# A change to a kernel

A Trainium2 kernel in raw Bass. Each change is traced through the code before it is run; then its result is given, and at the end why.

## The inputs

From the reference program:

~~~python
D_MODEL = 1024
BATCH = 1
SEQ = 512
DEPTH = 1
SSM_WIDTH = D_MODEL // 2
SSM_GROUP = 16
SSM_GROUPS = SSM_WIDTH // SSM_GROUP
SSM_STATE = 64
DT_MIN = 1e-3
DT_MAX = 1e-1
N_HEADS = 8
HEAD_DIM = 64
ATTN_WIDTH = N_HEADS * HEAD_DIM
IDX_HEADS = 8
IDX_DIM = 64
TOPK_KEYS = 256
Q_BLOCK = 128
N_EXPERTS = 32
TOP_K = 4
D_FF = D_MODEL
SWIGLU_LIMIT = 7.0
SWIGLU_ALPHA = 1.702
MOE_BLOCK = 128
N_BRANCHES = 2
LN_EPS = 1e-5
DEEPNORM_ALPHA = (2 * DEPTH) ** 0.25
DEEPNORM_BETA = (8 * DEPTH) ** -0.25
IN_SIZES = (SSM_WIDTH, ATTN_WIDTH, ATTN_WIDTH, ATTN_WIDTH, IDX_HEADS * IDX_DIM, IDX_DIM, IDX_HEADS, N_BRANCHES * D_MODEL)
IN_WIDTH = SSM_WIDTH + 3 * ATTN_WIDTH + IDX_HEADS * IDX_DIM + IDX_DIM + IDX_HEADS + N_BRANCHES * D_MODEL
kernel_name = "hybrid_s5_dsa_moe_deepnorm"
_drawn_inputs = setup_inputs
def setup_inputs(seed: int = 0) -> dict:
    key = jax.random.key(seed)
    ks = jax.random.split(key, 26)
    f32 = jnp.float32
    def nrm(k, shape, scale):
        return scale * jax.random.normal(k, shape, f32)
    nl, d = DEPTH, D_MODEL
    n_idx = jnp.arange(SSM_STATE, dtype=f32)
    g_shape = (nl, SSM_GROUPS, SSM_STATE)
    return {
        "x": nrm(ks[0], (BATCH, SEQ, d), 1.0),
        "ln_in_g": 1.0 + nrm(ks[1], (d,), 0.02),
        "ln_in_b": nrm(ks[2], (d,), 0.02),
        "w_in": nrm(ks[3], (nl, d, IN_WIDTH), d ** -0.5),
        "b_gate": nrm(ks[4], (nl, N_BRANCHES * d), 0.02),
        "lam_re": -0.5 + nrm(ks[5], g_shape, 0.01),
        "lam_im": math.pi * n_idx + nrm(ks[6], g_shape, 0.01),
        "log_dt": jax.random.uniform(ks[7], (nl, SSM_GROUPS), f32, math.log(DT_MIN), math.log(DT_MAX)),
        "b_re": nrm(ks[8], (nl, SSM_GROUPS, SSM_STATE, SSM_GROUP), (2 * SSM_GROUP) ** -0.5),
        "b_im": nrm(ks[9], (nl, SSM_GROUPS, SSM_STATE, SSM_GROUP), (2 * SSM_GROUP) ** -0.5),
        "c_re": nrm(ks[10], (nl, SSM_GROUPS, SSM_GROUP, SSM_STATE), 0.5),
        "c_im": nrm(ks[11], (nl, SSM_GROUPS, SSM_GROUP, SSM_STATE), 0.5),
        "d_skip": nrm(ks[12], (nl, SSM_GROUPS, SSM_GROUP), 1.0),
        "w_glu": nrm(ks[13], (nl, SSM_WIDTH, 2 * d), SSM_WIDTH ** -0.5),
        "w_attn_proj": nrm(ks[14], (nl, ATTN_WIDTH, d), ATTN_WIDTH ** -0.5),
        "w_o": nrm(ks[15], (nl, d, d), DEEPNORM_BETA * d ** -0.5),
        "ln1_g": 1.0 + nrm(ks[16], (nl, d), 0.02),
        "ln1_b": nrm(ks[17], (nl, d), 0.02),
        "w_router": nrm(ks[18], (nl, d, N_EXPERTS), d ** -0.5),
        "b_router": nrm(ks[19], (nl, N_EXPERTS), 0.01),
        "w_up": nrm(ks[20], (nl, N_EXPERTS, d, 2 * D_FF), d ** -0.5),
        "b_up": nrm(ks[21], (nl, N_EXPERTS, 2 * D_FF), 0.02),
        "w_down": nrm(ks[22], (nl, N_EXPERTS, D_FF, d), DEEPNORM_BETA * D_FF ** -0.5),
        "b_down": nrm(ks[23], (nl, N_EXPERTS, d), 0.02),
        "ln2_g": 1.0 + nrm(ks[24], (nl, d), 0.02),
        "ln2_b": nrm(ks[25], (nl, d), 0.02),
    }
def setup_inputs(seed=0):
    import zlib
    import numpy as np
    out = dict(_drawn_inputs(seed))
    spreads = {}
    factors = {'b_gate': 24.376,
     'lam_re': 64.0,
     'b_router': 3.365,
     'b_up': 8.0,
     'b_down': 6.424,
     'ln2_g': 8.141,
     'ln2_b': 8.007,
     'b_re': 3.373,
     'b_im': 2.874,
     'c_re': 3.028,
     'c_im': 3.312}
    for name, (base, spread) in spreads.items():
        noise = np.random.default_rng([zlib.crc32(name.encode()), seed]).standard_normal(out[name].shape)
        drawn = base * np.exp(spread * noise) if base else spread * noise
        out[name] = jnp.asarray(drawn.astype(out[name].dtype))
    for name, factor in factors.items():
        out[name] = (out[name] * factor).astype(out[name].dtype)
    return out
~~~

## The kernel

This version passes the check below. Parts that the changes do not touch are left out, as marked.

~~~python
from contextlib import ExitStack
import concourse.bass as bass
from concourse import mybir
ACT = mybir.ActivationFunctionType
ALU = mybir.AluOpType
AXL = mybir.AxisListType
F32 = mybir.dt.float32
F32R = mybir.dt.float32r
BF16 = mybir.dt.bfloat16
I32 = mybir.dt.int32
U32 = mybir.dt.uint32
P = 128
SEQ = 512
DM = 1024
TT = SEQ // P
KD = DM // P
SSM = 512
GROUP = 16
STATES = 64
SJ = SSM // GROUP * STATES // P
HEADS = 8
HD = 64
NSEL = min(256, SEQ // 4)
NE = 32
TOPK = 4
DFF = 1024
BLK = 96
NB = NE + SEQ * TOPK // BLK + 1
# ... lines 29 to 59 left out
        self.engine, self.sem, self.n, self.base = engine, sem, 0, None
# ... lines 61 to 64 left out
def build(nc, a, out):
# ... lines 66 to 76 left out
    with ExitStack() as ctx:
        def sb(name, shape, dt=F32):
            return ctx.enter_context(nc.sbuf_tensor(name, shape, dt))
        def sem(name):
            return ctx.enter_context(nc.semaphore(name))
# ... lines 82 to 88 left out
        craw = ring[:, 4, 0:1024].rearrange("p (r q n) -> p r q n", r=2, q=4)
        bT = ring[:, 4, 1024:2048].rearrange("p (r q n) -> p r q n", r=2, q=4)
        small = ring[:, 4, 2048:2048 + KD * NSMALL].rearrange("p (k n) -> p k n", k=KD)
        cblk = ring[:, 5, 0:1536].rearrange("p (r j c) -> p r j c", r=3, j=SJ)
# ... lines 93 to 97 left out
        qiT = sb("qiT", [P, 4, SEQ])
        kiT = sb("kiT", [P, SEQ])
        wi = sb("wi", [P, TT, HEADS])
        far = sb("far", [P, TT, SEQ])
        ident = sb("ident", [P, P])
        tcol = sb("tcol", [P, SEQ])
        qpos = sb("qpos", [P, TT])
        gb = sb("gb", [P, 2, DM])
# ... lines 106 to 112 left out
        mvx = sb("mvx", [P, TT, 2])
        rsx = sb("rsx", [P, TT, 2])
        eps = sb("eps", [P, 1])
        half_pi = sb("half_pi", [P, 1])
        stats = sb("stats", [P, 2, 6])
        mv = sb("mv", [P, 2])
        rstd = sb("rstd", [P, 2])
        spw = sb("spw", [P, 24, SJ])
        tcol_i = far[:, 3, :].bitcast(I32)
        braw = far[:, 0:2, 0:SJ * GROUP].rearrange("p r (j c) -> p r j c", c=GROUP)
        bblk = far[:, 2:4, :].rearrange("p r (j c) -> p r j c", c=2 * GROUP)
# ... lines 124 to 128 left out
        part_lo = sb("part_lo", [P, SEQ])
# ... lines 130 to 150 left out
        before = sb("before", [P, P], BF16)
# ... lines 152 to 162 left out
        slot_now = sb("slot_now", [BLK, 1], I32)
        tok_now = sb("tok_now", [BLK, 1], I32)
# ... lines 165 to 170 stand in the diff
        etab = sb("etab", [1, NB + 1])
        bias3 = sb("bias3", [96, 2 * DFF], BF16)
# ... lines 173 to 176 left out
        xcmp = far[0:1, 0:2, :].rearrange("o a b -> o (a b)")[:, 0:BTAIL * NE].rearrange("o (b e) -> o b e", e=NE)
# ... lines 178 to 181 left out
        hT1 = far[:, 2:4, :].rearrange("p a t -> p (a t)").rearrange("p (k t) -> p k t", k=KD)
# ... lines 183 to 198 left out
        a_hi, a_lo = (over(f"a_{q}", [P, KD, BLK], F32R, at_v, 4096 * r) for r, q in enumerate(("hi", "lo")))
        act_s = far[0:BLK, 0:2, :]
# ... lines 201 to 206 stand in the diff
        s_par = [sem(f"params{i}_loaded") for i in range(4)]
        s_small = sem("small_loaded")
# ... lines 209 to 212 left out
        s_uhi, s_ulo, s_gluhi, s_glulo = (sem(x) for x in ("u_upper", "u_lower", "glu_weights_upper",
                                                           "glu_weights_lower"))
# ... lines 215 to 221 stand in the diff
        s_lnT, s_hT = sem("xhat_transposed"), sem("hT_ready")
        s_hrow = sem("h_rows_ready")
        s_tile, s_tile_a, s_tile_v = sem("tile_done"), sem("tile_taken_by_scalar"), sem("tile_taken_by_vector")
        s_dt, s_sc = sem("dt_ready"), sem("sincos_ready")
        s_th, s_prod = sem("theta_ready"), sem("phase_products_ready")
        s_bb, s_bbT, s_bT = sem("b_blocks_ready"), sem("b_transposed"), sem("bT_ready")
        s_cT, s_cblk, s_tau = sem("c_transposed"), sem("c_blocks_ready"), sem("turns_ready")
        s_ph, s_trig, s_phfree = sem("phase_ready"), sem("trig_ready"), sem("phase_used")
        s_bu, s_bufree = sem("bu_done"), sem("bu_taken")
        s_st, s_stfree = sem("states_ready"), sem("states_used")
        s_yfree, s_gelu = sem("y_taken"), sem("gelu_done")
        s_dot, s_relu, s_relufree = sem("dots_done"), sem("relu_ready"), sem("relu_used")
        s_masked, s_far0 = sem("scores_masked"), sem("first_tile_distances")
# ... lines 235 to 251 left out
        s_gat, s_tnow, s_rnow = sem("rows_gathered"), sem("tokens_picked"), sem("rows_picked")
# ... lines 253 to 258 left out
        s_ysb, s_yout = sem("y_ready"), sem("pool_adds_done")
        s_yld = [sem(f"y_loaded{t}") for t in range(TT)]
        s_gts, s_grow, s_ggat = sem("gates_ready"), sem("gate_rows_written"), sem("gates_gathered")
# ... lines 262 to 267 stand in the diff
        FRONT += [("glu", 0), ("glu", 1), ("att", 0), ("wo", 0), ("wo", 1)]
        NFRONT = len(FRONT)
# ... lines 270 to 277 left out
        taken, na, nv = [], 0, 0
        for _, _, who in tiles:
            na, nv = na + (who == "a"), nv + (who == "v")
            taken.append((s_tile_a, na) if who == "a" else (s_tile_v, nv))
        first_tile = {}
        for n, (kind, _, _) in enumerate(tiles):
            first_tile.setdefault(kind, n)
        tiles_upto = [4, 8, 14, 18, 22, 26, 30, 34, 38, 46, 54, 62]
        def gates_after(i):
            return {3: 1, HEADS - 1: 3}.get(i % HEADS, 0)
# ... lines 288 to 292 left out
                count += 32 if FRONT[c][0] == "glu" else 16
            engine.wait_ge(s_w[n % 2], count)
# ... lines 295 to 300 stand in the diff
        def part_no(t, c):
            return t * PARTS + AHEAD + c
# ... lines 303 to 311 left out
        def _(sp):
            for t in range(TT):
                sp.dma_start(h[:, t, :], x_v[:, t, :]).then_inc(s_x[t], 16)
            def chunk(n):
# ... lines 316 to 330 left out
                else:
                    src = w_o[:, :, 512 * c:512 * c + 512] if kind == "wo" else w_in[:, :, c:c + 512]
                    sp.dma_start(dst.rearrange("p (k n) -> p k n", k=KD), src).then_inc(s_w[n % 2], 16)
# ... lines 334 to 336 left out
            for r, nm in enumerate(("c_re", "c_im")):
                src = a[nm][0].rearrange("(q g) c n -> (g c) q n", q=4)
                for dup in range(2):
                    sp.dma_start(craw[:, r, :, 64 * dup:64 * dup + 64], src).then_inc(s_par[2], 16)
            sp.dma_start(small, w_in[:, :, C_KI:C_KI + 72]).then_inc(s_small, 16)
            for n in range(1, NFRONT):
                chunk(n)
                if n == 3:
                    sp.wait_ge(s_tile, first_tile["wi"] + 1)
                    sp.dma_start(kiT[64:128, :], kiT[0:64, :]).then_inc(s_kdup, 16)
                if n == 8:
                    sp.wait_ge(s_stfree, SJ // 4)
                    for r, nm in enumerate(("ln_in_g", "ln_in_b")):
                        sp.dma_start(gb[:, r, :], a[nm].partition_broadcast(P)).then_inc(s_gb1, 16)
# ... lines 351 to 357 left out
            def up(t, c, e, p):
                src = a["w_up"][0, bass.ds(e, 1), P * p:P * p + P, :].rearrange("o p n -> p (o n)")
                sp.dma_start(raw_of(c), src).then_inc(s_raw[(AHEAD + c) % NRAW], 16)
            def down(t, c, e, p):
                src = a["w_down"][0, bass.ds(e, 1), 2 * P * p:2 * P * p + 2 * P, :].rearrange("o (p k) n -> p (o k n)", k=2)
                sp.dma_start(raw_of(c), src).then_inc(s_raw[(AHEAD + c) % NRAW], 16)
# ... lines 364 to 371 left out
            final = sp.value_load(etab_i[0:1, NB:NB + 1], min_val=NE - 1, max_val=NB - 2)
            sp.wait_ge(s_gat, 16)
            with sp.Fori(0, final) as i:
# ... lines 375 to 382 left out
            now = sp.value_load(etab_i[0:1, bass.ds(final, 1)], min_val=0, max_val=NE - 1)
            for c in range(4):
                sp.wait_ge(s_lo, part_no(final, c) - NRAW + 1)
# ... lines 386 to 392 stand in the diff
                sp.wait_ge(s_oln, t + 1)
# ... lines 394 to 396 left out
        def _(pool):
            step = Steps(pool, s_g)
            g = nc.gpsimd
            step(g.memset(ident[:, :], 0.0))
            g.affine_select(out=ident[:, :], in_=ident[:, :], compare_op=ALU.not_equal, fill=1.0, base=0,
                            pattern=[[-1, P]], channel_multiplier=1).then_inc(s_const, 1)
# ... lines 403 to 408 stand in the diff
                tau = spw[:, 20, j:j + 1]
                f, r = phase[:, j % 4, :], whole
                lo = rest[j % 2]
                step(g.tensor_scalar(r, tcol[:, :], tau, ROUND, ALU.mult, ALU.add))
                step(g.tensor_scalar(r, r, ROUND, None, ALU.subtract))
                pool.wait_ge(s_prod, 2 * j + 2)
                step(g.tensor_tensor(f, f, r, ALU.subtract))
                step(g.tensor_tensor(f, f, lo, ALU.add))
# ... lines 417 to 423 left out
            g.dma_start(first_list.rearrange("(p b) o -> p (b o)", p=BLK), empty[:, 0:NE]).then_inc(s_yout, 16)
# ... lines 425 to 430 left out
            pool.wait_ge(s_far0, 1)
# ... lines 432 to 439 left out
            for m in range(16):
# ... lines 441 to 447 left out
                g.tensor_tensor(glu_part(wg_lo[:, slot].rearrange("p (k r) n -> p k r n", r=2), m), w,
                                wglu_hi[:, m % 8], ALU.subtract).then_inc(s_glulo, 1)
# ... lines 450 to 452 left out
            for t in range(TT):
                step(g.tensor_tensor(h[:, t, :], h[:, t, :], gb[:, 0, :], ALU.mult))
                g.tensor_tensor(h[:, t, :], h[:, t, :], gb[:, 1, :], ALU.add).then_inc(s_hrow, 1)
# ... lines 456 to 464 left out
            g.tensor_tensor(braw_b, braw_b, brem, ALU.subtract).then_inc(s_bs, 1)
            pool.wait_ge(s_bs, 1)
            pool.wait_ge(s_bc, 2)
            g.tensor_tensor(braw_b[third, :], braw_b[third, :], brem[third, :], ALU.subtract).then_inc(s_bs, 1)
# ... lines 469 to 479 left out
            zero, last_tok, last_row = (pool.alloc_register(x) for x in ("nothing", "last_token", "last_gate"))
            pool.reg_mov(zero, 0)
            def gather(i):
                pool.wait_ge(s_tnow, i + 1)
                pool.reg_add(last_tok, zero, SEQ - 1)
                g.indirect_dma_start(xg[:, :], None, h1_rows,
                                     bass.IndirectOffsetOnAxis(ap=tok_now[:, 0:1], axis=0),
                                     bounds_check=last_tok, oob_is_err=False).then_inc(s_gat, 16)
            def gates_in(i):
                pool.wait_ge(s_rnow, i + 1)
# ... lines 490 to 493 left out
            def rows_out(i):
                pool.wait_ge(s_ysb, i * 2 + 3)
                pool.reg_add(last_tok, zero, SEQ - 1)
                g.indirect_dma_start(sum_rows, bass.IndirectOffsetOnAxis(ap=tok_out[:, 0:1], axis=0),
                                     ysb.rearrange("p a b -> p (a b)"), None, bounds_check=last_tok,
                                     oob_is_err=False, compute_op=ALU.add).then_inc(s_yout, 16)
            pool.wait_ge(s_yout, 16)
# ... lines 501 to 511 left out
            final = pool.value_load(etab_i[0:1, NB:NB + 1], min_val=NE - 1, max_val=NB - 2)
# ... lines 513 to 520 left out
            def blk(i, place=None):
# ... lines 522 to 526 left out
                rows_out(i)
# ... lines 528 to 530 left out
            pool.wait_ge(s_scat_m, 16 * MORE_TILES * TOPK)
            g.dma_start(slots[:, NE:], more_list.rearrange("(p b) o -> p (b o)", p=BLK)).then_inc(s_slots_m, 16)
# ... lines 533 to 540 stand in the diff
            s = nc.scalar
            step = Steps(act, s_a)
            for row, src in ((0, a["lam_re"][0].rearrange("(j w) n -> j (w n)", w=2)),
                             (SJ, a["lam_im"][0].rearrange("(j w) n -> j (w n)", w=2)),
# ... lines 545 to 548 left out
                act.dma_start(ptin[row:row + src.shape[0], :], src).then_inc(s_ptl, 16)
            act.dma_start(ldt[2 * SJ:3 * SJ, :], a["log_dt"][0].rearrange("(j w) -> j w", w=2)).then_inc(s_ptl, 16)
            act.wait_ge(s_ptT, 1)
            s.activation(ptab[:, :], ps[2][:, 0:NPAR], ACT.Copy).then_inc(s_ptab, 1)
            for t in range(TT):
                act.wait_ge(s_var, t + 1)
                s.activation(rsx[:, t, 0:1], mvx[:, t, 1:2], ACT.Sqrt, bias=eps[:, 0:1]).then_inc(s_rstd, 1)
            act.wait_ge(s_ptab, 1)
# ... lines 557 to 570 stand in the diff
                if j >= 4:
                    act.wait_ge(s_phfree, j - 3)
                s.activation(phase[:, j % 4, :], tcol[:, :], ACT.Copy, scale=spw[:, 21, j:j + 1]).then_inc(s_prod, 1)
                s.activation(rest[j % 2], tcol[:, :], ACT.Copy, scale=spw[:, 22, j:j + 1]).then_inc(s_prod, 1)
            def trigs(j):
                if j + 3 < SJ:
                    phase_products(j + 3)
                act.wait_ge(s_ph, j + 1)
                if j >= 2:
                    act.wait_ge(s_st, j - 1)
                s.activation(trig[:, j % 2, 1, :], phase[:, j % 4, :], ACT.Sin, scale=TWO_PI).then_inc(s_trig, 1)
                step(s.activation(trig[:, j % 2, 0, :], phase[:, j % 4, :], ACT.Abs))
                s.activation(trig[:, j % 2, 0, :], trig[:, j % 2, 0, :], ACT.Sin, scale=-TWO_PI,
                             bias=half_pi[:, 0:1]).then_inc(s_phfree, 1)
            def gelu(q):
                act.wait_ge(s_yfree, q + 1)
                s.activation(uT[:, q, :], uT[:, q, :], ACT.Gelu_apprx_tanh).then_inc(s_gelu, 1)
            def relus(n):
# ... lines 589 to 592 left out
                s.activation(relu[:, n % 2, 0:NQT[t]], ps[DOT_BANKS[n % 4]][:, 0:NQT[t]], ACT.Relu,
                             scale=64.0 ** -0.5).then_inc(s_relu, 1)
            def take(n):
                kind, i, _ = tiles[n]
                act.wait_ge(s_tile, n + 1)
                src = ps[n % 2]
# ... lines 599 to 606 left out
                elif kind == "wi":
                    ins = s.activation(wi[:, :, :].rearrange("p t h -> p (t h)"), src[:, 0:TT * HEADS], ACT.Copy,
                                       scale=HEADS ** -0.5)
                else:
                    dst = {"u": uT, "qi": qiT, "q": qT, "k": kT, "v": v}[kind]
                    ins = s.activation(dst[:, i, :], src[:, :], ACT.Copy)
# ... lines 613 to 615 left out
            act.wait_ge(s_const, 2)
# ... lines 617 to 619 left out
            n += 1
            phase_products(2)
            for q in range(8):
                act.wait_ge(s_bbT, q + 1)
                r, qq = q // 4, q % 4
                s.activation(bT[:, r, qq, :], ps[4 + q % 4][:, 0:P], ACT.Copy).then_inc(s_bT, 1)
            TAKEN_BY = [1, 2, 3, 4, 5, 7, 8, 10, 11, 13, 14, 15, 16, 18, 19, 20]
            for j in range(SJ):
                trigs(j)
                while n <= TAKEN_BY[j]:
                    take(n)
                    n += 1
            while tiles[n][0] != "g":
# ... lines 633 to 638 stand in the diff
                    take(n)
                    n += 1
# ... lines 641 to 643 left out
            while tiles[n][0] == "g":
                take(n)
                n += 1
                if g_done == 13:
                    act.wait_ge(s_far, TT - 1)
                    act.wait_ge(s_gelu, 4)
                    s.activation(u_hi[:, :, :], uT[:, :, :], ACT.Copy).then_inc(s_uhi, 1)
                g_done += 1
            def exps(i):
# ... lines 653 to 656 left out
                s.activation(prob[:, i % 2, 0:NQT[t]], logit[:, i % 2, 0:NQT[t]], ACT.Exp, scale=HD ** -0.5,
                             bias=amax[:, i % 2:i % 2 + 1], accum_out=rsum[:, t, hh:hh + 1]).then_inc(s_pr, 1)
            def keep_pT(i):
# ... lines 660 to 663 left out
                s.activation(pT[:, i % 2, 0:NQT[t]], ps[7][:, 0:NQT[t]], ACT.Copy).then_inc(s_pT, 1)
            for i in range(len(STEPS) + 2):
# ... lines 666 to 672 left out
                if i >= 2 and STEPS[i - 2][1] == HEADS - 1:
                    t = STEPS[i - 2][0]
                    act.wait_ge(s_oTp, t + 1)
                    s.activation(qiT[:, :, P * t:P * t + P], ps[3][:, :].rearrange("p (k q) -> p k q", k=4),
                                 ACT.Copy).then_inc(s_oT, 1)
# ... lines 678 to 681 left out
            for r, nm in enumerate(("ln1_g", "ln1_b")):
                act.dma_start(gb[:, r, :], a[nm][0].partition_broadcast(P)).then_inc(s_gb2, 16)
            wait_chunk(act, 12)
            for i in range(KD):
# ... lines 686 to 691 left out
                s.activation(mix_hi[:, i, :], mixT[:, i, :], ACT.Copy).then_inc(s_mixhi, 1)
            def hi(t, c):
# ... lines 694 to 696 left out
                s.activation(hi_of(c)[:, :], raw_of(c), ACT.Copy).then_inc(s_hi, 1)
# ... lines 698 to 701 left out
            s.activation(brem, bias3[:, :], ACT.Copy).then_inc(s_bc, 1)
            for t in range(TT):
                act.wait_ge(s_var, TT + t + 1)
                s.activation(rsx[:, t, 0:1], mvx[:, t, 1:2], ACT.Sqrt, bias=eps[:, 0:1]).then_inc(s_rstd, 1)
                if t == 1:
                    act.wait_ge(s_bs, 1)
                    step(s.activation(bias3[third, :], braw_b[third, :], ACT.Copy))
                    s.activation(brem[third, :], bias3[third, :], ACT.Copy).then_inc(s_bc, 1)
                if t == 2:
                    step(s.activation(bias3[second, :], braw_b[second, :], ACT.Copy))
                    act.wait_ge(s_bs, 2)
                    s.activation(bias3[third, :], braw_b[third, :], ACT.Copy).then_inc(s_b3l, 1)
# ... lines 714 to 718 left out
                for r in range(2):
# ... lines 720 to 722 left out
                    s.activation(hT1[:, 4 * r:4 * r + 4, :], ps[6 + r][:, :].rearrange("p (k q) -> p k q", k=4),
                                 ACT.Copy).then_inc(s_h1e, 1)
# ... lines 725 to 766 left out
            def y_back(t, c):
                act.wait_ge(s_ggat, t * 16 + 16)
                act.wait_ge(s_cu, part_no(t, c) + 1)
                for r in range(2):
                    s.activation(ysb[:, r, :], ps[4 + r][0:BLK, :], ACT.Copy, scale=gate_now[:, 0:1]).then_inc(s_ysb, 1)
            act.wait_ge(s_gbf, 2 * TT)
            act.sem_inc(s_ysb, 1)
            act.wait_ge(s_tab, 1)
            final = act.value_load(etab_i[0:1, NB:NB + 1], min_val=NE - 1, max_val=NB - 2)
# ... lines 776 to 780 left out
            for t in range(TT):
                act.wait_ge(s_var, 2 * TT + t + 1)
                s.activation(rsx[:, t, 0:1], mvx[:, t, 1:2], ACT.Sqrt, bias=eps[:, 0:1]).then_inc(s_rstd, 1)
        @block.vector
        def _(dve):
# ... lines 786 to 789 left out
            def measure(t):
# ... lines 791 to 793 left out
                d.bn_aggr(mvx[:, t, :], stats[:, :, :]).then_inc(s_var, 1)
# ... lines 795 to 801 left out
            d.tensor_copy(ptin[2 * SJ:3 * SJ, :].rearrange("j (w n) -> j w n", w=2),
                          ldt[2 * SJ:3 * SJ, :].unsqueeze(2).to_broadcast([SJ, 2, STATES])).then_inc(s_ptx, 1)
# ... lines 804 to 811 left out
            d.tensor_tensor(W(1), lr, W(0), ALU.mult).then_inc(s_th, 1)
# ... lines 813 to 817 left out
            d.tensor_scalar(W(4), W(3), PI_SAFE, -PI_SAFE, ALU.min, ALU.max).then_inc(s_th, 1)
# ... lines 819 to 821 left out
            d.tensor_tensor(W(22), W(20), W(21), ALU.subtract).then_inc(s_tau, 1)
            dve.wait_ge(s_sc, 2)
            step(d.tensor_tensor(W(9), W(2), W(7), ALU.mult))
            step(d.tensor_scalar(W(9), W(9), 1.0, None, ALU.subtract))
# ... lines 826 to 828 left out
            step(d.tensor_tensor(W(11), W(11), W(12), ALU.add))
            step(d.reciprocal(W(11), W(11)))
            for dst, (p0, q0), (p1, q1), op in ((14, (9, lr), (10, li), ALU.add), (15, (10, lr), (9, li), ALU.subtract)):
# ... lines 832 to 835 left out
            dve.wait_ge(s_par[1], 32)
# ... lines 837 to 843 stand in the diff
                for w in range(2):
                    rows = slice(64 * w, 64 * w + 64)
                    ins = d.tensor_tensor(bblk[rows, r, :, GROUP * w:GROUP * w + GROUP], tmp[rows, 0], tmp[rows, 1], op)
                    if r == 1 and w == 1:
# ... lines 848 to 854 stand in the diff
                for w in range(2):
                    rows = slice(64 * w, 64 * w + 64)
                    ins = d.tensor_scalar(cblk[rows, r, :, GROUP * w:GROUP * w + GROUP], src[rows, :, w, :],
                                          sign, None, ALU.mult)
                    if (r, w) == (1, 1):
                        ins.then_inc(s_cblk, 1)
                        dve.wait_ge(s_cblk, 1)
                    else:
                        step(ins)
            def s5(j):
# ... lines 865 to 871 left out
                d.tensor_tensor(m[:, 3, :], br[:, :], sn, ALU.mult).then_inc(s_bufree, 1)
                dve.wait_ge(s_bufree, j + 1)
# ... lines 874 to 876 left out
                step(d.tensor_tensor_scan(m[:, 1, :], decay, m[:, 0, :], 0.0, ALU.mult, ALU.add))
                step(d.tensor_tensor_scan(m[:, 3, :], decay, m[:, 2, :], 0.0, ALU.mult, ALU.add))
# ... lines 879 to 884 left out
                d.tensor_tensor(w[:, 3, :], m[:, 3, :], c, ALU.mult).then_inc(s_st, 1)
                dve.wait_ge(s_st, j + 1)
            def y_out(q):
                dve.wait_ge(s_stfree, q + 1)
                d.scalar_tensor_tensor(uT[:, q, :], uT[:, q, :], dskip[:, q:q + 1], ps[5 - q % 2][:, :],
                                       ALU.mult, ALU.add).then_inc(s_yfree, 1)
            for j in range(SJ):
# ... lines 892 to 904 stand in the diff
                nk = NQT[t]
                sc = score[:, t % 2, 0:nk]
                for hh in range(HEADS):
                    n = HEADS * (t - 1) + hh
                    dve.wait_ge(s_relu, n + 1)
                    src, wcol = relu[:, n % 2, 0:nk], wi[:, t, hh:hh + 1]
                    if hh == 0:
                        ins = d.tensor_scalar(sc, src, wcol, None, ALU.mult)
                    else:
# ... lines 914 to 919 stand in the diff
                    step(d.match_replace(sc, top8[:, :], sc, TAKEN))
                step(d.tensor_scalar(far[:, t, 0:nk], sc, TAKEN, FAR, ALU.not_equal, ALU.mult))
                d.scalar_tensor_tensor(far[:, t, 0:nk], far[:, t, 0:nk], qpos[:, t:t + 1], tcol[:, 0:nk],
                                       ALU.add, ALU.subtract).then_inc(s_far, 1)
# ... lines 924 to 926 left out
            d.tensor_tensor(u_lo[:, :, :], uT[:, :, :], u_hi[:, :, :], ALU.subtract).then_inc(s_ulo, 1)
# ... lines 928 to 939 left out
            def value(i):
                n = first_tile["gg"] + 2 * i + 1
                dve.wait_ge(s_tile, n + 1)
                dve.wait_ge(s_tile_a, taken[n - 1][1])
# ... lines 944 to 962 left out
            def mix_lower(i):
                dve.wait_ge(s_mixhi, i + 1)
                d.tensor_tensor(mix_lo[:, i, :], mixT[:, i, :], mix_hi[:, i, :], ALU.subtract).then_inc(s_mixlo, 1)
            for i in range(8):
# ... lines 967 to 970 left out
                d.tensor_tensor(mixT[:, i, :], gate[:, i, :], mix_t[:, 0, :], ALU.add).then_inc(s_mix, 1)
# ... lines 972 to 987 left out
            def lo(t, c):
                dve.wait_ge(s_hi, part_no(t, c) + 1)
                d.tensor_tensor(lo_of(c)[:, :], raw_of(c), hi_of(c)[:, :], ALU.subtract).then_inc(s_lo, 1)
            dve.wait_ge(s_hrow, TT)
            dve.wait_ge(s_gb2, 32)
            for t in range(TT):
                for r in range(2):
                    n = 2 * t + r
                    dve.wait_ge(s_wo, n + 1)
                    d.scalar_tensor_tensor(h[:, t, 512 * r:512 * r + 512], h[:, t, 512 * r:512 * r + 512], ALPHA,
                                           ps[2 + n % 4][:, :], ALU.mult, ALU.add).then_inc(s_wofree, 1)
# ... lines 999 to 1001 left out
                d.bn_aggr(mvx[:, t, :], stats[:, :, :]).then_inc(s_var, 1)
# ... lines 1003 to 1066 left out
            def sums(t):
                for r in range(2):
                    dve.wait_ge(s_gb, 2 * t + r + 1)
                    bank = ps[(0, 3)[r]] if t == 1 else ps[4 + r]
                    d.scalar_tensor_tensor(h[:, t, 512 * r:512 * r + 512], h[:, t, 512 * r:512 * r + 512], ALPHA,
                                           bank[:, :], ALU.mult, ALU.add).then_inc(s_gbf, 1)
# ... lines 1073 to 1082 left out
            def T_lo(dst, upper, half, job, bank):
                dve.wait_ge(s_thi, job + 1)
                four = lambda x: x[:, 4 * half:4 * half + 4, :].rearrange("p k t -> p (k t)")
                d.tensor_tensor(four(dst), ps[bank][:, 0:4 * BLK], four(upper), ALU.subtract).then_inc(s_tlo, 1)
# ... lines 1087 to 1105 left out
            def next_row(i):
                dve.wait_ge(s_yout, i * 16 + 16)
                step(d.tensor_copy(row_now[:, :], slots[:, bass.ds(i, 1)]))
                d.tensor_scalar(tok_out[:, :], row_now[:, :], 2, None, ALU.arith_shift_right).then_inc(s_rnow, 1)
# ... lines 1110 to 1112 left out
            final = dve.value_load(etab_i[0:1, NB:NB + 1], min_val=NE - 1, max_val=NB - 2)
# ... lines 1114 to 1154 left out
            with dve.Fori(NE - 2, final) as i:
                step.base, step.n = before_loop + (i - TT) * PER, 0
                blk(i)
                assert step.n == PER
            for half in range(2):
# ... lines 1160 to 1175 stand in the diff
            for t in range(TT):
                measure_last(t)
# ... lines 1178 to 1181 left out
        def _(pe):
            mm, tr = nc.tensor.matmul, nc.tensor.transpose
            pe.wait_ge(s_const, 1)
            pe.wait_ge(s_ptx, 1)
            tr(ps[2][:, 0:NPAR], ptin[0:NPAR, :], ident[0:NPAR, 0:NPAR]).then_inc(s_ptT, 1)
# ... lines 1187 to 1197 left out
            def tile(n, chunk_n, last=False):
                kind, i, _ = tiles[n]
                if n >= 2:
                    pe.wait_ge(*taken[n - 2])
# ... lines 1202 to 1213 left out
                elif kind in ("gg", "val"):
# ... lines 1215 to 1219 left out
                    for k in range(4):
                        mm(o[:, :], wglu_hi[:, m % 8, k, :], u_hi[:, k, :], start=k == 0, stop=False)
                        mm(o[:, :], wglu_hi[:, m % 8, k, :], u_lo[:, k, :], start=False, stop=False)
                        ins = mm(o[:, :], w_lower[:, k, :], u_hi[:, k, :], start=False, stop=k == 3)
                elif kind == "at":
                    w = w.rearrange("p (k n) -> p k n", k=4)
                    for k in range(4):
                        ins = mm(o[:, :], w[:, k, P * i:P * i + P], qiT[:, k, :], start=k == 0, stop=k == 3)
                else:
                    w = w.rearrange("p (k n) -> p k n", k=KD)
                    c = P * (i % 4)
                    for k in range(KD):
                        ins = mm(o[:, :], w[:, k, c:c + P], hT[:, k, :], start=k == 0, stop=k == KD - 1)
# ... lines 1233 to 1235 left out
            tile(n, 0)
            n += 1
            pe.wait_ge(s_par[2], 64)
            for r in range(2):
                for q in range(4):
                    tr(ps[2 + r][:, P * q:P * q + P], craw[:, r, q, :], ident[:, :]).then_inc(s_cT, 1)
            pe.wait_ge(s_bb, 1)
            for q in range(8):
                r, qq = q // 4, q % 4
                if q >= 4:
                    pe.wait_ge(s_bT, q - 3)
# ... lines 1247 to 1253 stand in the diff
                if p >= 1:
                    pe.wait_ge(s_bufree, 2 * p)
                for r in range(2):
                    for j in (2 * p, 2 * p + 1):
                        rows = slice(32 * (j % 4), 32 * (j % 4) + 32)
                        ins = mm(ps[2 + 4 * (j % 2) + r][:, :], bT[rows, r, j // 4, :], uT[rows, j // 4, :], start=True,
# ... lines 1260 to 1265 stand in the diff
                for k, r in enumerate((0, 2, 1, 1)):
                    for j in range(4 * q, 4 * q + 4):
                        rows = slice(32 * (j % 4), 32 * (j % 4) + 32)
                        ins = mm(ps[5 - q % 2][rows, :], cblk[:, r, j, :], w_st[j % 5][:, k, :], start=k == 0, stop=k == 3)
                ins.then_inc(s_stfree, 1)
# ... lines 1271 to 1275 left out
            for i, c in enumerate(flat):
# ... lines 1277 to 1281 left out
                n += 1
                if i in y_at:
# ... lines 1284 to 1290 stand in the diff
                if g % 4 == 0:
                    arrive(5 + g // 4)
# ... lines 1293 to 1304 stand in the diff
                    rows, pair = slice(64 * (j % 2), 64 * (j % 2) + 64), j % HEADS // 2
# ... lines 1306 to 1312 stand in the diff
                gate_tile(n)
                n += 1
            def qk(i):
# ... lines 1316 to 1319 left out
                for j in (i, i + 1):
                    t, hh = STEPS[j]
                    rows = slice(64 * (hh % 2), 64 * (hh % 2) + 64)
                    ins = mm(ps[QK_BANKS[j % 3]][:, 0:NQT[t]], qT[rows, hh // 2, P * t:P * t + P],
# ... lines 1324 to 1352 left out
            pe.wait_ge(s_st, SJ)
# ... lines 1354 to 1461 left out
            def down_part(t, c, p):
                if p == 0:
                    pe.wait_ge(s_ysb, t * 2 + 1)
# ... lines 1465 to 1506 left out
            final = pe.value_load(etab_i[0:1, NB:NB + 1], min_val=NE - 1, max_val=NB - 2)
            with pe.Fori(0, final) as i:
                blk(i)
            pe.wait_ge(s_act, final * 2 + 2)
            for half in range(2):
                T4(a_cols(half), final * 4 + 4 + half, 6 + half)
# ... lines 1513 to 1518 stand in the diff
def kernel(**inputs):
# ... lines 1520 to 1532 left out
~~~

## The check

Each version is built for the chip and then run in the instruction-level simulator with its race detector on. The run must end, and the outputs must be finite and agree with the reference within bounds. A version can fail by a data race, a semaphore race, a deadlock, NaN or inf, wrong values, a read of memory that it has not written, or a refusal by the build. The simulator fills memory that was never written with NaN and refuses most reads of bytes that still belong to an earlier tile.

## Change 1, to the kernel above

~~~diff
--- before.py
+++ after.py
@@ -165,6 +165,7 @@
         row_now = sb("row_now", [BLK, 1], I32)
         tok_out = sb("tok_out", [BLK, 1], I32)
         gate_now = sb("gate_now", [BLK, 1])
+        last_tok = sb("last_tok", [BLK, 1])
         all_exp = sb("all_exp", [P, TT, NE])
         in_first = sb("in_first", [P, TT, BLK])
         etab_i = sb("etab_i", [1, NB + 1], I32)
@@ -201,6 +202,7 @@
         sig = [qiT[0:BLK, r, :] for r in range(2)]
         swl = [qiT[0:BLK, 2 + r, :] for r in range(2)]
         ysb = far[0:BLK, 2:4, :]
+        last_hot = qiT[0:BLK, 0, :]
         ps = [ctx.enter_context(nc.psum_tensor(f"ps{i}", [P, 512], F32)) for i in range(8)]
         s_x = [sem(f"x{t}_loaded") for t in range(TT)]
         s_dend = sem("last_vector_steps")
@@ -215,7 +217,7 @@
         s_wohi, s_wolo, s_mixhi, s_mixlo = (sem(x) for x in ("w_o_upper", "w_o_lower", "mix_upper", "mix_lower"))
         s_w1o = sem("w_o_right_loaded")
         s_kdup = sem("index_keys_copied")
-        s_const = sem("pool_constants")
+        s_const, s_clear = sem("pool_constants"), sem("block_tiles_cleared")
         s_one = sem("row_space_cleared")
         s_d, s_a, s_g = sem("vector_steps"), sem("scalar_steps"), sem("pool_steps")
         s_xhat, s_rstd, s_var = sem("xhat_ready"), sem("std_ready"), sem("var_ready")
@@ -262,6 +264,7 @@
         s_inf, s_tok0 = sem("first_block_marked"), sem("first_tokens_summed")
         s_gd, s_gdT, s_gdTe = sem("dense_gates_ready"), sem("dense_gates_transposed"), sem("dense_gates_taken")
         s_gb, s_gbf, s_acc = sem("gated_biases_done"), sem("sums_begun"), sem("first_sums_written")
+        s_hot, s_fin = sem("last_rows_marked"), sem("last_sums_done")
         s_oln, s_out = sem("out_ready"), sem("out_written")
         FRONT = [("u", C_U), ("qi", C_QI), ("q", C_Q), ("k", C_K), ("v", C_V)]
         FRONT += [("g", C_G + 512 * i) for i in range(4)]
@@ -295,6 +298,7 @@
         def glu_part(whole, m):
             r, c = 1 - m % 2, P * (m // 2 % 4)
             return whole[:, :, r, c:c + P]
+        LAST_BANKS = ((0, 1), (2, 3), (6, 7), (4, 5))
         NQT = [P * (t + 1) for t in range(TT)]
         DOT_BANKS, QK_BANKS = (5, 6, 2, 3), (4, 5, 6)
         STEPS = [(t, hh) for t in range(TT) for hh in range(HEADS)]
@@ -386,7 +390,7 @@
                 down(final, c, now, c)
             for t in range(TT):
                 if t == 0:
-                    out_rows = sp.snap(final * 16 + 32)
+                    out_rows = sp.snap(final * 16 + 16)
                     sp.wait_ge(s_yout, out_rows)
                 sp.dma_start(h[:, t, :], sum_rows[P * t:P * t + P, :]).then_inc(s_yld[t], 16)
             for t in range(TT):
@@ -403,6 +407,8 @@
             step(g.iota(tcol_i[:, :], pattern=[[1, SEQ]], base=0, channel_multiplier=0))
             g.tensor_copy(tcol[:, :], tcol_i[:, :]).then_inc(s_const, 1)
             pool.wait_ge(s_const, 2)
+            step(g.memset(bblk[:, :, :, :], 0.0))
+            g.memset(cblk[:, :, :, :], 0.0).then_inc(s_clear, 1)
             for j in range(SJ):
                 if j == 0:
                     pool.wait_ge(s_tau, 1)
@@ -533,8 +539,7 @@
             with pool.Fori(MIXED, final) as i:
                 blk(i)
             gates_in(final)
-            rows_out(final)
-            pool.wait_ge(s_yout, final * 16 + 32)
+            pool.wait_ge(s_yout, final * 16 + 16)
             pool.wait_ge(s_gat, final * 16 + 32)
         @block.scalar
         def _(act):
@@ -557,14 +562,14 @@
             s.activation(spw[:, 0, :], sp_in[:, 2, :], ACT.Exp).then_inc(s_dt, 1)
             act.wait_ge(s_th, 1)
             s.activation(spw[:, 2, :], spw[:, 1, :], ACT.Exp).then_inc(s_dt, 1)
+            act.wait_ge(s_th, 2)
+            s.activation(spw[:, 5, :], spw[:, 4, :], ACT.Sin).then_inc(s_sc, 1)
+            step(s.activation(spw[:, 6, :], spw[:, 4, :], ACT.Abs))
+            s.activation(spw[:, 7, :], spw[:, 6, :], ACT.Sin, scale=-1.0, bias=half_pi[:, 0:1]).then_inc(s_sc, 1)
             for k in range(KD):
                 act.wait_ge(s_lnT, k + 1)
                 s.activation(hT[:, k, :], ps[4 + k % 4][:, :], ACT.Identity, scale=gbc[:, 0, k:k + 1],
                              bias=gbc[:, 1, k:k + 1]).then_inc(s_hT, 1)
-            act.wait_ge(s_th, 2)
-            s.activation(spw[:, 5, :], spw[:, 4, :], ACT.Sin).then_inc(s_sc, 1)
-            step(s.activation(spw[:, 6, :], spw[:, 4, :], ACT.Abs))
-            s.activation(spw[:, 7, :], spw[:, 6, :], ACT.Sin, scale=-1.0, bias=half_pi[:, 0:1]).then_inc(s_sc, 1)
             def phase_products(j):
                 if j >= 2:
                     act.wait_ge(s_ph, j - 1)
@@ -633,6 +638,7 @@
                 take(n)
                 n += 1
             g_done = 0
+            act.wait_ge(s_st, SJ)
             for i in range(24):
                 relus(i)
                 for _ in range(gates_after(i)):
@@ -837,7 +843,7 @@
             cr, ci = (spw[:, q, :].unsqueeze(2).to_broadcast([P, SJ, GROUP]) for q in (14, 15))
             tmp = m[:, 0:2, 0:SJ * GROUP].rearrange("p r (j c) -> p r j c", c=GROUP)
             dve.wait_ge(s_const, 2)
-            step(d.memset(bblk[:, :, :, :], 0.0))
+            dve.wait_ge(s_clear, 1)
             for r, (x0, x1, op) in enumerate(((cr, ci, ALU.subtract), (ci, cr, ALU.add))):
                 step(d.tensor_tensor(tmp[:, 0], x0, braw[:, 0], ALU.mult))
                 step(d.tensor_tensor(tmp[:, 1], x1, braw[:, 1], ALU.mult))
@@ -848,7 +854,6 @@
                         ins.then_inc(s_bb, 1)
                     else:
                         step(ins)
-            step(d.memset(cblk[:, :, :, :], 0.0))
             for r, sign in ((0, 1.0), (2, -1.0), (1, -1.0)):
                 dve.wait_ge(s_cT, 4 * (r % 2) + 4)
                 src = ps[2 + r % 2][:, :].rearrange("p (j w c) -> p j w c", w=2, c=GROUP)
@@ -892,13 +897,6 @@
                 s5(j)
                 if j >= 5 and j % 4 == 1:
                     y_out((j - 5) // 4)
-            y_out(3)
-            step(d.tensor_tensor(m[:, 0, 0:P], ident[:, :], tcol[:, 0:P], ALU.mult))
-            step(d.reduce_sum(qpos[:, 0:1], m[:, 0, 0:P], AXL.X))
-            for t in range(1, TT):
-                step(d.tensor_scalar(qpos[:, t:t + 1], qpos[:, 0:1], float(P * t), None, ALU.add))
-            dve.wait_ge(s_bbT, 8)
-            d.tensor_scalar(far[:, 0, :], tcol[:, :], -1.0, qpos[:, 0:1], ALU.mult, ALU.add).then_inc(s_far0, 1)
             dve.wait_ge(s_tile, first_tile["g"])
             dve.wait_ge(s_tile_a, taken[first_tile["wi"]][1])
             for t in range(1, TT):
@@ -914,6 +912,14 @@
                         ins = d.scalar_tensor_tensor(sc, src, wcol, sc, ALU.mult, ALU.add)
                     ins.then_inc(s_relufree, 1)
                     dve.wait_ge(s_relufree, n + 1)
+                    if n == 3:
+                        y_out(3)
+                        step(d.tensor_tensor(part_lo[:, 0:P], ident[:, :], tcol[:, 0:P], ALU.mult))
+                        step(d.reduce_sum(qpos[:, 0:1], part_lo[:, 0:P], AXL.X))
+                        for t in range(1, TT):
+                            step(d.tensor_scalar(qpos[:, t:t + 1], qpos[:, 0:1], float(P * t), None, ALU.add))
+                        dve.wait_ge(s_bbT, 8)
+                        d.tensor_scalar(far[:, 0, :], tcol[:, :], -1.0, qpos[:, 0:1], ALU.mult, ALU.add).then_inc(s_far0, 1)
                 dve.wait_ge(s_masked, t + 1)
                 for _ in range(NSEL // 8):
                     step(d.max(top8[:, :], sc))
@@ -1160,16 +1166,21 @@
                 T_lo(a_lo, a_hi, half, final * 4 + 4 + half, 6 + half)
             next_row(final)
             step = Steps(dve, s_dend)
+            dve.wait_ge(s_rnow, final + 1)
+            step(d.tensor_copy(last_tok[:, :], tok_out[:, :]))
+            d.tensor_scalar(last_hot, tcol[0:BLK, :], last_tok[:, 0:1], None, ALU.is_equal).then_inc(s_hot, 1)
             def measure_last(t):
-                dve.wait_ge(s_yld[t], 16)
                 for r in range(2):
-                    step(d.bn_stats(stats[:, r, :], h[:, t, 512 * r:512 * r + 512]))
+                    dve.wait_ge(s_fin, 2 * t + r + 1)
+                    step(d.bn_stats(stats[:, r, :], ps[LAST_BANKS[t][r]][:, :]))
                 d.bn_aggr(mvx[:, t, :], stats[:, :, :]).then_inc(s_var, 1)
                 dve.wait_ge(s_var, 2 * TT + t + 1)
             def shift_last(t):
                 dve.wait_ge(s_rstd, 2 * TT + t + 1)
                 step(d.reciprocal(rsx[:, t, 1:2], rsx[:, t, 0:1]))
-                step(d.scalar_tensor_tensor(h[:, t, :], h[:, t, :], mvx[:, t, 0:1], gb[:, 0, :], ALU.subtract, ALU.mult))
+                for r in range(2):
+                    step(d.scalar_tensor_tensor(h[:, t, 512 * r:512 * r + 512], ps[LAST_BANKS[t][r]][:, :], mvx[:, t, 0:1],
+                                                gb[:, 0, 512 * r:512 * r + 512], ALU.subtract, ALU.mult))
                 d.scalar_tensor_tensor(h[:, t, :], h[:, t, :], rsx[:, t, 1:2], gb[:, 1, :], ALU.mult, ALU.add)\
                     .then_inc(s_oln, 1)
             dve.wait_ge(s_gb3, 32)
@@ -1247,7 +1258,6 @@
                 tr(ps[4 + q % 4][:, 0:P], bblk[:, r, 4 * qq:4 * qq + 4, :].rearrange("p j c -> p (j c)"), ident[:, :])\
                     .then_inc(s_bbT, 1)
             pe.wait_ge(s_bT, 8)
-            pe.wait_ge(s_cblk, 1)
             def bu(p):
                 if p % 2 == 0:
                     pe.wait_ge(s_tile_a, p // 2 + 1)
@@ -1260,6 +1270,8 @@
                                  stop=True)
                 ins.then_inc(s_bu, 1)
             def ymm(q):
+                if q == 0:
+                    pe.wait_ge(s_cblk, 1)
                 pe.wait_ge(s_st, 4 * q + 4)
                 if q > 1:
                     pe.wait_ge(s_yfree, q - 1)
@@ -1284,7 +1296,6 @@
                     ymm(y_at[i])
                 if i in bu_at:
                     bu(bu_at[i])
-            ymm(3)
             def gate_tile(n):
                 g = n - first_tile["g"]
                 pe.wait_ge(*taken[n - 2])
@@ -1293,12 +1304,8 @@
                 for k in range(KD):
                     ins = mm(ps[n % 2][:, :], gate_weights(g)[:, k, :], hT[:, k, :], start=k == 0, stop=k == KD - 1)
                 ins.then_inc(s_tile, 1)
-            pe.wait_ge(*taken[n - 1])
-            pe.wait_ge(s_kdup, 16)
-            for i in range(0, 24, 2):
+            def dots(i):
                 t = 1 + i // HEADS
-                if i == 0:
-                    pe.wait_ge(s_yfree, 3)
                 if i >= 4:
                     pe.wait_ge(s_relu, i - 2)
                 for j in (i, i + 1):
@@ -1306,7 +1313,19 @@
                     ins = mm(ps[DOT_BANKS[j % 4]][:, 0:NQT[t]], qiT[rows, pair, P * t:P * t + P], kiT[rows, 0:NQT[t]],
                              start=True, stop=True)
                 ins.then_inc(s_dot, 1)
-                for _ in range(gates_after(i + 1)):
+            pe.wait_ge(s_kdup, 16)
+            pe.wait_ge(s_yfree, 3)
+            pe.wait_ge(s_bufree, SJ)
+            dots(0)
+            dots(2)
+            pe.wait_ge(*taken[n - 1])
+            gate_tile(n)
+            n += 1
+            ymm(3)
+            for i in range(0, 24, 2):
+                if i >= 4:
+                    dots(i)
+                for _ in range(gates_after(i + 1) if i > 2 else 0):
                     gate_tile(n)
                     n += 1
             while n < first_tile["gg"]:
@@ -1513,6 +1532,18 @@
             pe.wait_ge(s_tlo, final * 4 + 6)
             for c in range(4):
                 down_part(final, c, c)
+            for t in range(TT):
+                if t == TT - 1:
+                    pe.wait_ge(s_ysb, final * 2 + 3)
+                pe.wait_ge(s_yld[t], 16)
+                for r in range(2):
+                    mm(ps[LAST_BANKS[t][r]][:, :], ident[:, :], h[:, t, 512 * r:512 * r + 512], start=True, stop=False)
+                if t == 0:
+                    pe.wait_ge(s_hot, 1)
+                    pe.wait_ge(s_ysb, final * 2 + 3)
+                for r in range(2):
+                    mm(ps[LAST_BANKS[t][r]][:, :], last_hot[:, P * t:P * t + P], ysb[:, r, :], start=False,
+                       stop=True).then_inc(s_fin, 1)
 NAMES = ["x", "ln_in_g", "ln_in_b", "w_in", "b_gate", "lam_re", "lam_im", "log_dt", "b_re", "b_im", "c_re", "c_im",
          "d_skip", "w_glu", "w_attn_proj", "w_o", "ln1_g", "ln1_b", "w_router", "b_router", "w_up", "b_up",
          "w_down", "b_down", "ln2_g", "ln2_b"]
~~~

### Trace

1. Hunks in diff order:
 - New `last_tok` [96,1], 4 bytes per partition.
 - `last_hot` is an alias of `qiT[0:BLK, 0, :]`.
 - New semaphores `s_clear`, `s_hot`, `s_fin`; new constant `LAST_BANKS`.
 - SP: `out_rows` becomes `final * 16 + 16`.
 - Pool clears `bblk` and `cblk` before its phase loop; the vector memsets go.
 - Pool drops `rows_out(final)` and lowers its last `s_yout` wait.
 - Scalar: the two Sin results move ahead of the `hT` copies; a `s_st >= SJ` wait precedes the relus.
 - Vector: `y_out(3)`, the `qpos` work and `far[:, 0, :]` move into the score loop at `n == 3`, with scratch `part_lo` instead of `m`.
 - Vector tail: builds `last_hot`, takes statistics and shift from PSUM.
 - PE: the `s_cblk` wait moves to `ymm(0)`; `dots(0)`, `dots(2)` and one gate tile run before `ymm(3)`; the tail adds identity and one-hot matmuls.

2. Do the Pool memsets hit live bytes? `bblk` is `far[:, 2:4, :]`, and `tcol_i` is `far[:, 3, :]`. Pool has `pool.wait_ge(s_const, 2)` after the copy out of `tcol_i`, so that read is complete. The `bblk` memset is a `step`, and the `cblk` memset carries `s_clear`. The vector engine has `dve.wait_ge(s_clear, 1)` before its first block write. Other early users of `ring[:, 5]` are in left-out lines. The printed lines show no conflict.

3. Scalar order: `s_th` 2 comes from `W(4)`, whose chain needs `s_dt` 1, and that is issued before the moved Sin. The printed part of that chain waits on no `s_hT`. The writer of `half_pi` is left out.

4. PE banks in the new opening. `DOT_BANKS` is (5,6,2,3), so `dots(0)` writes banks 5 and 6, and `dots(2)` writes 2 and 3. `bu` used 2, 3, 6, 7, closed by `pe.wait_ge(s_bufree, SJ)`. `ymm(2)` used bank 5, closed by `pe.wait_ge(s_yfree, 3)`. `ymm(3)` uses bank 5-1=4, disjoint from the four dot banks; bank 4's previous y is released by `s_yfree` 2.

5. Gate tile counts. PE issues one gate tile after `dots(2)`, zero at i=4 (`gates_after(5)`), and three at i=6 (`gates_after(7)`). Scalar takes one after `relus(3)` and three after `relus(7)`. The counts match. The first dots no longer wait for `taken[n - 1]`, but tile n-1 itself waited for `taken[n - 3]`, well past the qi tiles.

6. Now the vector score loop, run by hand. Its head is `for t in range(1, TT):`, then `nk = NQT[t]`, `sc = score[:, t % 2, 0:nk]`, and `for hh in range(HEADS):` with `n = HEADS * (t - 1) + hh`.
 - t=1, hh=0: n=0, wait `s_relu` 1, increment `s_relufree` to 1, wait for 1.
 - hh=1 and 2: n=1 and 2, `s_relufree` goes to 2 and 3.
 - hh=3: n=3, `s_relufree` reaches 4 and the wait for 4 passes. Then `if n == 3:` is entered.

7. Can `y_out(3)` be served here? It waits for `s_stfree` 4, from `ymm(3)`. PE needs `dots(0)`, `dots(2)`, `taken[21]` and the gate tile, none of which needs relu 4 or later. `ymm(3)` waits for `s_st` 16, already given. So this placement is not itself a cycle, as far as printed lines go.

8. Which names does the inserted block assign? It contains `for t in range(1, TT):` around the `qpos` writes. This is a plain Python loop in the same function as the outer `for t`. With TT=4 it runs t=1,2,3 and leaves t equal to 3. In the earlier version it stood outside the score loop, where that did no harm. Does anything restore t before the next head? The following printed lines are the `far[:, 0, :]` write and then the next `hh`. The outer iterator rebinds t only after all heads.

9. Next head, hh=4, with t=3: n = 8*(3-1)+4 = 20. The engine waits `s_relu >= 21`, while the vector engine has freed only 4 relus. `relu` has two slots (`n % 2`). The guard inside `relus` is in left-out lines, so the argument should not rest on it alone. Suppose 21 relus did arrive. The operation issues with `ins.then_inc(s_relufree, 1)`, giving `s_relufree` = 5, and then `dve.wait_ge(s_relufree, n + 1)` asks for 21. Every printed increment of this semaphore comes from this vector loop, one per head. The same instruction stream is standing at the wait, so 5 never becomes 21. This hang holds for every schedule.

10. What would values have been? `sc` and `nk` keep t=1, while `wi[:, t, ...]` would use tile 3, and the mask wait would ask for `s_masked` 4. These are behind the stop, so no output is reached.

11. Tail counts, briefly.
 - `s_yout` starts with 16 and gains 16 for each of `final` blocks: `final*16+16`, consistent.
 - `s_ysb` is 1 plus 2(final+1) = 2·final+3, matching the PE wait.
 - Banks 6 and 7 are released by `s_tlo >= final*4+6`; banks 4 and 5 by that `s_ysb` wait, placed at t=3.
 - `s_fin` reaches 2t+r+1 in issue order. The Trainium skill's TensorE page says matmuls complete in program order, so the identity reads of `h[:, t]` precede `shift_last`.

12. Tail operands: `last_hot` is [96,512] at partition 0 and `ysb` is [96,2,512], so K is 96 on both. The VectorE instructions take one PSUM tensor each, which the PSUM page permits. Pool's local `last_tok` register shadows the buffer only inside Pool's function.

13. Weighing: the tail rewrite, early clears and reordered dots show no printed fault. The rebound `t` in the score loop makes the vector engine wait for 21 on a semaphore only it raises, at 5 at most. It lies early in the kernel and depends on no timing. Forecast: the simulator stops with engines waiting for ever, the vector engine in the score loop at hh=4 of the first scored tile.

Verdict before the run: it deadlocks (chance of passing: 3 in 100).

### Result

The version failed with a data race.

~~~text
PsumBankConflict: PSUM bank conflict (core 0): PE WRITE(ps2) and the earlier DVE READ(ps2) both use PSUM bank 2, partitions 0-31, and nothing orders them: the earlier instruction is DVE instruction #61 and engine PE is only synchronized with DVE instructions through #58.
Prior Instruction I-2155 : DVE TensorScalarPtr wait:S[c_transposed]>=4 out=[dt.float32@ring_set+21504:[[24576, 64], [32, 16], [1, 16]]] in=[dt.float32@ps2_set:[[512, 64], [32, 16], [1, 16]], -1] op0=AluOpType.mult reverse0=False op1=AluOpType.bypass reverse1=False apply_transpose=False is_tensor_scalar_addr=False is_scalar_tensor_tensor=False is_tensor_tensor_scan=False negate_second_output=False  update:S[vector_steps]++1
Current Instruction I-4402 :  PE Matmult wait:S[tile_taken_by_scalar]>=1 out=[dt.float32@ps2_set:[[512, 128], [1, 512]]] in=[dt.float32@uT_set:[[2048, 32], [1, 512]], dt.float32@ring_set+17408:[[24576, 32], [1, 128]]] start_tensor_calc=True stop_tensor_calc=True tile_size=(32, 128) tile_position=(0, 0) 
  F
~~~

## Trying a fix

DVE instruction #61 reads `ps2` for `cblk`, after `c_transposed` 4; PE's matmul in `bu(0)` writes `ps2`, waiting on `tile_taken_by_scalar` 1. PE is ordered behind DVE only through #58, likely the last block write carrying `s_bb`. The `cblk` writes read banks 2 and 3 after that. Moving `pe.wait_ge(s_cblk, 1)` into `ymm(0)` protected the use of `cblk` but not those banks, which `bu(0)` fills first. The printed end of the message is cut. The wait belongs at `bu(0)`, before all four of its bank writes; it then also covers `ymm(0)`. Steps 8 and 9 found a second fault, still hidden: the inner `qpos` loop rebinds `t`, so `s_relufree` can never satisfy the next wait. That loop needs its own name.

~~~diff
--- before.py
+++ after.py
@@ -917,6 +917,6 @@
                         step(d.tensor_tensor(part_lo[:, 0:P], ident[:, :], tcol[:, 0:P], ALU.mult))
                         step(d.reduce_sum(qpos[:, 0:1], part_lo[:, 0:P], AXL.X))
-                        for t in range(1, TT):
-                            step(d.tensor_scalar(qpos[:, t:t + 1], qpos[:, 0:1], float(P * t), None, ALU.add))
+                        for tq in range(1, TT):
+                            step(d.tensor_scalar(qpos[:, tq:tq + 1], qpos[:, 0:1], float(P * tq), None, ALU.add))
                         dve.wait_ge(s_bbT, 8)
                         d.tensor_scalar(far[:, 0, :], tcol[:, :], -1.0, qpos[:, 0:1], ALU.mult, ALU.add).then_inc(s_far0, 1)
@@ -1260,4 +1260,6 @@
             pe.wait_ge(s_bT, 8)
             def bu(p):
+                if p == 0:
+                    pe.wait_ge(s_cblk, 1)
                 if p % 2 == 0:
                     pe.wait_ge(s_tile_a, p // 2 + 1)
@@ -1271,6 +1273,4 @@
                 ins.then_inc(s_bu, 1)
             def ymm(q):
-                if q == 0:
-                    pe.wait_ge(s_cblk, 1)
                 pe.wait_ge(s_st, 4 * q + 4)
                 if q > 1:
~~~

`s_cblk` rises with the last `cblk` write, so both bank readers are complete before `bu(0)`. Its producers need only the transposes and the early clears, both issued before it, so no cycle appears. With `tq`, the score loop keeps t=1 and the next wait asks for 5. The remaining risk is what these faults hid: left-out aliases of `part_lo`, `score` and `relu` against the delayed `ymm(3)`, the place of `gelu(3)`, and the rewritten tail. The printed counts there agree, so a pass is more likely than not. Chance of passing: 72 in 100.

The patched version passed the check.

The pass confirms that no reported race or hang remains; the patched version was not run on a chip. The patch cures both faults. It gives up the part of the change that let `bu(0)` run beside the `cblk` copies; other banks for the c transposes, with the b transposes moved too, could keep it. No run tested the `tq` rename alone. The guess of #58 fits: r=2, w=0 is the third copy after it.

## Why change 1 failed

The deciding rule is in the message and the Trainium skill's PSUM page: two engines in one bank and quadrant need an order. Before the change the `s_cblk` wait gave it; of the printed waits left after the c transposes, `s_bT` 8 and `s_tile_a` 1 come from the scalar engine, and `s_bb` 1 comes from the vector engine before its c copies. For the rebound `t`, the rule is that an engine cannot pass a wait which only its own later instructions could satisfy. A chip is exposed to the race: overlap raises a collision with wrong reads, and an early write destroys c values not yet copied. Whether the timing meets is not run.

The trace in hindsight. No step followed the moved `s_cblk` wait. Step 1 lists it, but step 4 takes up `bu` only as an earlier user of banks ("`bu` used 2, 3, 6, 7") and checks what comes after it. Nobody asked what the deleted wait protected in front of `bu`. The printed `src = ps[2 + r % 2]` beside `ps[2 + 4 * (j % 2) + r]`, with no other wait on the vector engine's c copies between, would have shown it.

Step 13's remark on the tail rewrite, early clears and reordered dots holds, but its list leaves out the moved wait. Its forecast, that the run stops in the hang, and the verdict of a deadlock are therefore false. The race occurs before any score.

Steps 8 and 9 are right by the code about the second fault. No run showed that hang, since the race was reported first, and the patched version no longer rebinds `t`.

To carry over. When a wait moves later on an engine's queue, list the memory read or written between its old and new place, here PSUM banks, and check each access against those of the other engine that the wait used to cover. A certain hang found later in the program does not end the search for an earlier race.
